# A change to a kernel

A Trainium2 kernel in Tile. Each change is traced through the code before it is run; then its result is given, and at the end why.

## The inputs

From the reference program:

~~~python
D_MODEL = 1024
BATCH = 1
SEQ = 512
DEPTH = 1
HEAD_DIM = 64
ROPE_DIM = HEAD_DIM // 4
ROPE_THETA = 500000.0
NORM_EPS = 1e-6
ATTN_SCALE = HEAD_DIM ** -0.5
NSA_HEADS = 8
NSA_GROUPS = 2
NSA_REP = NSA_HEADS // NSA_GROUPS
CMP_LEN = 32
CMP_STRIDE = 16
CMP_HIDDEN = 256
SEL_BLOCK = 64
SEL_TOPN = 8
WINDOW = 512
WIN_QBLOCK = 128
NSA_QCHUNK = 64
MOBA_HEADS = 8
MOBA_BLOCK = 256
MOBA_TOPK = 3
MOBA_QCHUNK = 16
PAD_MULT = 256
D_FF = ((-(-8 * D_MODEL // 3)) + 255) // 256 * 256
PLE_DIM = 256
IN_SPLITS = ((NSA_HEADS * HEAD_DIM,) + (NSA_GROUPS * HEAD_DIM,) * 6 + (3 * NSA_HEADS,)
             + (MOBA_HEADS * HEAD_DIM,) * 3 + (D_MODEL, D_MODEL))
IN_COLS = sum(IN_SPLITS)
IN_CUTS = tuple(int(c) for c in np.cumsum(IN_SPLITS)[:-1])
kernel_name = 'hybrid_nsa_moba_swiglu_ple'
_drawn_inputs = setup_inputs
def setup_inputs(seed: int = 0) -> dict:
    key = jax.random.key(seed)
    ks = jax.random.split(key, 25)
    def normal(k, shape, scale):
        return jax.random.normal(k, shape, jnp.float32) * scale
    def gain(k, n):
        return 1.0 + 0.1 * jax.random.normal(k, (DEPTH, n), jnp.float32)
    L, dh = DEPTH, HEAD_DIM
    nsa_w, moba_w = NSA_HEADS * dh, MOBA_HEADS * dh
    return {
        'x': normal(ks[0], (BATCH, SEQ, D_MODEL), 1.0),
        'p': normal(ks[1], (DEPTH, BATCH, SEQ, PLE_DIM), 1.0),
        'positions': jnp.tile(jnp.arange(SEQ, dtype=jnp.int32)[None, :], (BATCH, 1)),
        'g_mix': gain(ks[2], D_MODEL),
        'w_in': normal(ks[3], (L, D_MODEL, IN_COLS), D_MODEL ** -0.5),
        'nsa_q_gain': gain(ks[4], dh),
        'nsa_kc_gain': gain(ks[5], dh),
        'nsa_ks_gain': gain(ks[6], dh),
        'nsa_kw_gain': gain(ks[7], dh),
        'nsa_pe_k': normal(ks[8], (L, CMP_LEN, dh), 0.1),
        'nsa_pe_v': normal(ks[9], (L, CMP_LEN, dh), 0.1),
        'nsa_ck_w1': normal(ks[10], (L, CMP_LEN * dh, CMP_HIDDEN), (CMP_LEN * dh) ** -0.5),
        'nsa_ck_w2': normal(ks[11], (L, CMP_HIDDEN, dh), CMP_HIDDEN ** -0.5),
        'nsa_cv_w1': normal(ks[12], (L, CMP_LEN * dh, CMP_HIDDEN), (CMP_LEN * dh) ** -0.5),
        'nsa_cv_w2': normal(ks[13], (L, CMP_HIDDEN, dh), CMP_HIDDEN ** -0.5),
        'moba_q_gain': gain(ks[14], dh),
        'moba_k_gain': gain(ks[15], dh),
        'w_up_nsa': normal(ks[16], (L, nsa_w, D_MODEL), nsa_w ** -0.5),
        'w_up_moba': normal(ks[17], (L, moba_w, D_MODEL), moba_w ** -0.5),
        'w_out': normal(ks[18], (L, D_MODEL, D_MODEL), D_MODEL ** -0.5),
        'g_ffn': gain(ks[19], D_MODEL),
        'w_ffn_in': normal(ks[20], (L, D_MODEL, 2 * D_FF), D_MODEL ** -0.5),
        'w_ffn_out': normal(ks[21], (L, D_FF, D_MODEL), D_FF ** -0.5),
        'g_ple': gain(ks[22], D_MODEL),
        'w_ple_gate': normal(ks[23], (L, D_MODEL, D_MODEL), D_MODEL ** -0.5),
        'w_ple_proj': normal(ks[24], (L, PLE_DIM, D_MODEL), PLE_DIM ** -0.5),
    }
def setup_inputs(seed=0):
    import zlib
    import numpy as np
    out = dict(_drawn_inputs(seed))
    spreads = {}
    factors = {'nsa_q_gain': 7.878,
     'nsa_kc_gain': 8.0,
     'nsa_ks_gain': 8.0,
     'nsa_kw_gain': 8.0,
     'nsa_pe_k': 8.0,
     'nsa_pe_v': 4.021,
     'moba_q_gain': 7.311,
     'moba_k_gain': 7.804,
     'g_ple': 3.466}
    for name, (base, spread) in spreads.items():
        noise = np.random.default_rng([zlib.crc32(name.encode()), seed]).standard_normal(out[name].shape)
        drawn = base * np.exp(spread * noise) if base else spread * noise
        out[name] = __import__('jax').numpy.asarray(drawn.astype(out[name].dtype))
    for name, factor in factors.items():
        out[name] = (out[name] * factor).astype(out[name].dtype)
    return out
~~~

## The kernel

This version passes the check below. Parts that the changes do not touch are left out, as marked.

~~~python
from contextlib import ExitStack, nullcontext
import numpy as np
import concourse.bass as bass
import concourse.tile as tile
from concourse import mybir
from concourse._compat import with_exitstack
from concourse.masks import make_identity
F32 = mybir.dt.float32
F32R = mybir.dt.float32r
I32 = mybir.dt.int32
AF = mybir.ActivationFunctionType
OP = mybir.AluOpType
AX = mybir.AxisListType
PSUM = bass.MemoryType.PSUM
S = 512
D = 1024
KT = D // 128
QT = S // 128
DH = 64
# ... lines 20 to 26 stand in the diff
CH = 256
BIG = 1.0e30
WARM = 10
BIG_BUFS = 33
FILL_RATE = (0.95, 0.65, 80)
BEFORE_UM = 3
SCALE = "vvva"
INV_FREQ = [float.fromhex(v) for v in (
    "0x1.0000000000000p+0", "0x1.8d275e0000000p-3", "0x1.3411900000000p-5", "0x1.ddee9c0000000p-8",
    "0x1.72ba440000000p-10", "0x1.1f91f00000000p-12", "0x1.be21880000000p-15", "0x1.5a0f4e0000000p-17")]
def split_two_pi():
    from fractions import Fraction
    rest = Fraction(6283185307179586476925286766559, 10 ** 30)
    parts = []
    for _ in range(6):
        e = 0
        while rest * 2 ** e < 32:
            e += 1
        q = int(rest * 2 ** e)
        parts.append(float(Fraction(q, 2 ** e)))
        rest -= Fraction(q, 2 ** e)
    return parts
# ... lines 49 to 76 stand in the diff
            self.nc.vector.tensor_sub(l[:, a:b], t[:, a:b], h[:, a:b].bitcast(F32))
            yield
    def split(self, upto):
        while self.n_split < min(upto, len(self.units)):
            run(self.parts())
    def ahead(self):
        self.split(self.n_get + 2)
    def get(self, key):
        i = self.n_get
        assert self.units[i][0] == key, (self.units[i][0], key)
        self.n_get += 1
        self.split(i + self.depth)
        self.load(i + 6)
        return self.done.pop(i)
def run(gen):
    for _ in gen:
        pass
def weave(main, side, ratio=1.0, later=None, turn=0):
    acc, alive = 0.0, True
    for n, _ in enumerate(main):
        acc += ratio if later is None or n < turn else later
        while acc >= 1.0 and alive:
            acc -= 1.0
            try:
                next(side)
            except StopIteration:
                alive = False
        yield
    if alive:
        yield from side
def delay(gen, n):
    for _ in range(n):
        yield
    yield from gen
def chain(*gens):
    for g in gens:
        yield from g
def ordered(pattern, **gens):
    for c in pattern:
        if c != ".":
            next(gens[c], None)
        yield
    for g in gens.values():
        run(g)
def steps(gen, n):
    for _ in range(n):
        next(gen, None)
class Slabs:
    def __init__(self, make, name, dt=F32R):
        self.make, self.name, self.dt, self.tiles = make, name, dt, {}
    def tile(self, i):
        if i not in self.tiles:
            self.tiles[i] = self.make(f"{self.name}{i}", self.dt)
        return self.tiles[i]
    def __getitem__(self, k):
        return self.tile(k // 2)[:, k % 2, :]
@with_exitstack
def hybrid_kernel(ctx: ExitStack, tc: tile.TileContext, a, out):
    nc = tc.nc
    cp = ctx.enter_context(tc.tile_pool(name="cp", bufs=1))
    big = ctx.enter_context(tc.tile_pool(name="big", bufs=BIG_BUFS))
    wp = ctx.enter_context(tc.tile_pool(name="wp", bufs=3))
    pp = ctx.enter_context(tc.tile_pool(name="pp", bufs=3))
    sp = ctx.enter_context(tc.tile_pool(name="sp", bufs=5))
    ps = ctx.enter_context(tc.tile_pool(name="ps", bufs=1, space=PSUM))
# ... lines 142 to 147 stand in the diff
        return t.rearrange("p a b -> p (a b)")
    def slabs(name, dt=F32R):
        return Slabs(t4, name, dt)
    def t2(name, dt=F32):
        return sp.tile([128, 512], dt, name=name, tag="t2")
    def t5(name, dt=F32):
        return pp.tile([128, 1280], dt, name=name, tag="t5")
    def bank(name, tag, dt=F32):
        return ps.tile([128, 512], dt, name=name, tag=tag, bufs=2)
    def four(name, tags):
        return [bank(f"{name}{t}", tags[t // 2]) for t in range(QT)]
    def small(name, shape, dt=F32, bufs=2):
        return sp.tile(shape, dt, name=name, tag=name.rstrip("0123456789_"), bufs=bufs)
    def mixed(*names):
        for i in range(4):
            for nm in names:
                yield (nm, i), a[nm][i], {"cb": 512, "cc": 560}.get(nm, 1024)
    units = [*mixed("qm")]
    units += [(("kvc", i), a["kvc"][i], 1024) for i in range(2)]
    units += [*mixed("km", "k1"), *mixed("cb"), *mixed("v1", "qn"), *mixed("cc"), *mixed("vm")]
# ... lines 168 to 183 stand in the diff
    gv = cp.tile([128, 3, KT], F32, name="gv")
    A.dma_start(gv, a["gv"])
    pos_i = cp.tile([128, 5], I32, name="pos_i")
    A.dma_start(pos_i, a["pos"])
    xin = slabs("xin", F32)
    xh, xl = slabs("xh"), slabs("xl")
    def norm_split(src, gain, h, l):
        return (A.activation(h, src, AF.Copy, scale=gain).ins,
                V.scalar_tensor_tensor(l, src, gain, h.bitcast(F32), op0=OP.mult, op1=OP.subtract).ins)
    ssum = cp.tile([128, 512], F32, name="ssum")
    def add_square(src, first):
        if first:
            A.activation(ssum, src, AF.Square)
        else:
            q = t2("sqx")
            A.activation(q, src, AF.Square)
            G.tensor_tensor(ssum, ssum, q, op=OP.add)
    ones = cp.tile([128, 128], F32, name="ones")
    V.memset(ones, 1.0)
    wb = bank("warm", "v")
    for _ in range(WARM):
        T.matmul(wb[:, 0:128], ones, ones, start=True, stop=True)
    for kt in range(KT):
        nc.sync.dma_start(xin[kt], a["xT"][kt])
        if kt in (0, 3, 5):
            W.load(W.n_raw + 1)
    first = W.parts()
    next(first)
    for kt in range(KT):
        in_order = norm_split(xin[kt], gv[:, 0, kt:kt + 1], xh[kt], xl[kt])
        if kt == 0:
            with tc.issue_after(in_order[0]):
                next(first)
    xn = [t4(f"xn{tt}", F32) for tt in range(QT)]
    sq = cp.tile([128, QT], F32, name="sq")
    for tt in range(QT):
        nc.sync.dma_start(flat(xn[tt]), a["xN"][tt])
        A.activation(flat(xn[tt]), flat(xn[tt]), AF.Square, accum_out=sq[:, tt:tt + 1])
    hg = cp.tile([128, 6, 16], F32, name="hg")
    nc.sync.dma_start(hg, a["hg"].rearrange("(o h) d -> o h d", o=1).broadcast_to([128, 6, 16]))
    kg = cp.tile([128, 6], F32, name="kg")
    nc.sync.dma_start(kg[0:64], a["hgT"])
    pe = cp.tile([128, 2, 16], F32, name="pe")
    nc.sync.dma_start(pe, a["pe"])
    ident = cp.tile([128, 128], F32, name="ident")
    make_identity(nc, ident)
    identr = cp.tile([128, 128], F32R, name="identr")
    V.tensor_copy(identr, ident)
    pos_sum = cp.tile([64, 64], F32, name="pos_sum")
    V.tensor_copy(pos_sum, ident[0:64, 0:64])
    G.affine_select(pos_sum, pos_sum, pattern=[[0, 64]], base=-31, channel_multiplier=1,
                    compare_op=OP.not_equal, fill=1.0)
    half_neg = cp.tile([128, 32], F32, name="half_neg")
# ... lines 237 to 246 left out
        G.affine_select(t, t, pattern=[[128, t.shape[1]], [-16, NCMP]], base=-31, channel_multiplier=1,
                        compare_op=OP.is_ge, fill=f)
    cs2 = cp.tile([128, 5, 16], F32, name="cs2")
    sn2 = cp.tile([128, 5, 16], F32, name="sn2")
    def rope_tables():
# ... lines 252 to 267 left out
        ab = small("rb_", [128, 5, 8], bufs=1)
# ... lines 269 to 274 left out
    def rms_stats(name, tags="ss", sums=None):
        if sums is None:
            sums = bank(name + "b", tags[0])[:, :QT]
            for i in range(QT):
                T.matmul(sums[:, i:i + 1], ssum[:, i * 128:(i + 1) * 128], ones[:, 0:1], start=True, stop=True)
        ms = small("ms_", [128, QT])
        V.tensor_scalar(ms, sums, 1.0 / D, EPS, op0=OP.mult, op1=OP.add)
        rn = cp.tile([128, QT], F32, name=name + "rn")
        G.tensor_tensor(rn, ms, half_neg[:, :QT], op=OP.pow)
        rhn = cp.tile([128, QT], F32, name=name + "rh")
        V.tensor_scalar(rhn, rn, 0.5, None, op0=OP.mult)
        c = bank(name + "c", tags[1])
        dg = t2("dg")
        for i in range(QT):
            V.tensor_scalar(dg[:, i * 128:(i + 1) * 128], ident, rhn[:, i:i + 1], None, op0=OP.mult)
            T.matmul(c[:, i * 128:(i + 1) * 128], ones, dg[:, i * 128:(i + 1) * 128], start=True, stop=True)
        rb = cp.tile([128, 512], F32, name="rb", tag="rb", bufs=1)
        V.tensor_copy(rb, c)
        return rb, rn, rhn
    def natural(nm, n, banks):
        for u in range(4):
            wh, wl = W.get((nm, u))
            for tt in range(QT):
                sl = slice(tt * 128, (tt + 1) * 128)
                for j in range(2):
                    kt = 2 * u + j
                    h, l = xh[kt], xl[kt]
                    mh, ml = wh[:, j * n:(j + 1) * n], wl[:, j * n:(j + 1) * n]
# ... lines 303 to 308 left out
    def tmm(o, wh, wl, j, h, l, start, stop):
        sl = slice(j * 128, (j + 1) * 128)
        with tc.issue_after(anchors[-1]) if anchors else nullcontext():
            T.matmul(o, wh[:, sl], h, start=start, stop=False)
            T.matmul(o, wh[:, sl], l, start=False, stop=False)
            T.matmul(o, wl[:, sl], h, start=False, stop=stop)
    def ttile(key, o):
        wh, wl = W.get(key)
        for kt in range(KT):
            tmm(o, wh, wl, kt, xh[kt], xl[kt], kt == 0, kt == KT - 1)
            yield
    def head_norm(srcs, nh, np_, groups, rn=None, tt0=0, tables=None):
# ... lines 321 to 325 left out
        for g in groups:
# ... lines 327 to 330 left out
            ss, f = (small(nm, [128, 16])[p, :w] for nm in ("ss_", "hf_"))
# ... lines 332 to 362 left out
    tts = lambda tt: slice(tt * 128, (tt + 1) * 128)
    def split_turned(src, hl, gain):
        g = None if gain is None else gain[src[1]]
        x, hi, lo = src[0], hl[src[1]], hl[slice(64, 128) if src[1].start == 0 else slice(0, 64)]
# ... lines 367 to 402 left out
    nat = natural("qm", 512, qm_b)
# ... lines 404 to 410 left out
    G.affine_select(kgs, kgs, pattern=[[0, 6]], base=-16, channel_multiplier=1, compare_op=OP.is_ge, fill=1.0)
# ... lines 412 to 414 left out
    V.tensor_tensor(r20, rn0, rn0, op=OP.mult)
# ... lines 416 to 426 left out
    QM, KM, QN = slabs("QM"), slabs("KM"), slabs("QN")
# ... lines 428 to 448 left out
        V.scalar_tensor_tensor(kt_, o, 2.0, rb0, op0=OP.mult, op1=OP.mult)
# ... lines 450 to 472 left out
    def kv_chunk(banks, i, gi, tag):
        W.ahead()
        for tt in range(QT):
# ... lines 476 to 483 left out
        e, raw = (t2(nm).rearrange("p (k n) -> p k n", k=QT) for nm in ("kve", "kvr"))
        for tt in range(QT):
# ... lines 486 to 495 left out
    def hidden(nm, tag):
        o = bank(nm + "hid", tag)
        for u in range(4):
            wh, wl = W.get((nm + "1", u))
# ... lines 500 to 521 left out
    def cmp_kv(i, nm, tag):
# ... lines 523 to 526 left out
        th = t2("cth")[:, :128]
# ... lines 528 to 530 left out
        bv = th.rearrange("p (m c) -> p m c", m=2)
# ... lines 532 to 565 left out
    def cmp_scores():
        cd = t4("CD", F32)
        for half in range(2):
# ... lines 569 to 589 left out
            sv = s.rearrange("p (q h) -> p q h", q=2)
# ... lines 591 to 603 left out
    def beside(nat, ahead, after, side, wait):
        side = delay(side, wait)
# ... lines 606 to 621 left out
    side = ordered("fk.h.kh.c.hckh.c.c", f=finish(rest[1:]), h=heads(km_t, KM, "a", kg[:, 5:6]), c=cmp_kv(0, "k", "a"), k=kn)
# ... lines 623 to 626 left out
    side = ordered("ff", f=finish(rest))
# ... lines 628 to 631 left out
    side = ordered("khkhchch.c......kss.ss.ss.s.s", c=cmp_kv(1, "v", "a"), h=qn_h, k=kn, s=cmp_scores())
# ... lines 633 to 642 left out
    marks = []
    mark = cp.tile([128, 24], F32, name="mark")
    P_OFF = [0, 128, 384, 768]
    def attention(jobs):
# ... lines 647 to 649 left out
        def score(job, st, qts):
            b = bank("sb", "s")
            off = 0
            for qt in qts:
# ... lines 654 to 660 left out
                V.tensor_tensor_reduce(out=p, in0=o, in1=big_mask[:, 512 - n:512], op0=OP.add, op1=OP.min,
                                       scale=1.0, scalar=3.0e38, accum_out=st["m"][:, qt:qt + 1])
# ... lines 663 to 677 left out
        def turn(job, st, kbs):
            b = bank("pt", "b")
            off = 0
            for kb in kbs:
                st["off", kb] = off
                for qt in range(kb, QT):
                    last = T.transpose(b[:, off:off + 128],
# ... lines 685 to 696 left out
        def apply(job, st, kb):
# ... lines 698 to 700 left out
            cols = slice(st["off", kb], st["off", kb] + S - kb * 128)
# ... lines 702 to 711 left out
        for i in range(len(jobs) + 2):
# ... lines 713 to 736 left out
            if prev:
                turn(*prev, (1, 3))
                yield
                turn(*prev, (2,))
                apply(*prev, 0)
                yield
                apply(*prev, 1)
                apply(*prev, 3)
                yield
            old, prev = prev, cur
        anchors.clear()
    YM, YN = [slabs("YMh"), slabs("YMl")], [slabs("YNh"), slabs("YNl")]
    def k_of(src, name, j):
        return lambda: swap(src(), name, A), lambda: (src()[:, j, :], swaps[name][:, j, :])
    jobs = []
    for h in range(8):
        i, hh = divmod(h, 4)
        prep, k = k_of(lambda h=h: KM.tile(h // 2), f"M{h // 2}", h % 2)
        jobs.append(dict(h=h, first=True, last=True, q=QM[h], prep=prep, k=k, dst=YM, gate=None, cmp=None,
                         v=lambda kb, i=i, hh=hh: VM[i][kb // 2][:, kb % 2, hh]))
    for h in range(8):
        g = h // 4
        for kind in range(2):
            prep, k = k_of(lambda kind=kind: KN[kind], f"N{kind}", g)
            jobs.append(dict(h=h, first=kind == 0, last=kind == 1, q=QN[h], prep=prep, k=k, dst=YN,
                             gate=ginv[:, :, 3 * h + 1 + kind], cmp=(VC[:, h, :], g),
                             v=lambda kb, kind=kind, g=g: VN[kind][:, kb, g, :]))
    def up(nm, Y, done):
        for i in range(4):
            wh, wl = W.get((nm, i))
            os = []
            for j in range(2):
                o = bank(nm + "o", "a")
                os.append(o)
                for kt in range(4):
                    tmm(o, wh, wl, j * 4 + kt, Y[0][kt], Y[1][kt], kt == 0, kt == 3)
                    yield
                done(2 * i + j, o)
    def up_moba_done(o, b):
        t = GT[8 + o]
        V.scalar_tensor_tensor(t, t, 1.0, b, op0=OP.add, op1=OP.mult)
    VMt = [[t4(f"VM{i}{k}") for k in range(2)] for i in range(2)]
    VM = [[flat(VMt[i][k]).rearrange("p (k h d) -> p k h d", k=2, d=128) for k in range(2)] for i in range(2)]
    vm_b = four("vm", "sv")
    nat = natural("vm", 512, vm_b)
    att = attention(jobs)
    for n in range(16):
        next(nat)
        next(side, None)
        if n >= 12:
            tt = n - 12
# ... lines 788 to 809 stand in the diff
        V.scalar_tensor_tensor(ta, ta, 1.0, b, op0=OP.add, op1=OP.mult)
        G.tensor_tensor(ta, ta, tb, op=OP.add)
        A.activation(MH[o], ta, AF.Copy)
        V.tensor_sub(ML[o], ta, MH[o].bitcast(F32))
    for i in range(4):
        wh, wl = W.get(("un", i))
        os = [bank("uno", "ab"[j]) for j in range(2)]
        for kts in ((range(3), range(3, 4)) if i == 0 else (range(4),)):
            for j in range(2):
                for kt in kts:
# ... lines 820 to 851 stand in the diff
        j = len(ops[nm])
        h, l = (flat(t4(f"{nm}{x}{j}")) for x in "hl")
        c = cols(j)
# ... lines 855 to 976 stand in the diff
    def nat(w):
        n = w.shape[1]
        return f(w.reshape(4, 2, 128, n).transpose(0, 2, 1, 3).reshape(4, 128, 2 * n))
    def tra(w):
        k, m = w.shape
        return f(w.reshape(k // 128, 128, m // 128, 128).transpose(2, 1, 0, 3).reshape(m // 128, 128, k))
    def grp(t, n):
        m, p, k = t.shape
# ... lines 985 to 992 stand in the diff
    hg = np.concatenate([i[n] for n in ("nsa_q_gain", "nsa_kc_gain", "nsa_ks_gain", "nsa_kw_gain",
                                        "moba_q_gain", "moba_k_gain")], axis=0)
    def pet(p):
        return p[0].reshape(16, 2, DH).transpose(1, 2, 0).reshape(128, 16)
    return dict(
        xT=f(i["x"][0].T.reshape(KT, 128, S)),
        xN=f(i["x"][0].reshape(QT, 128, D)),
        pT=f(i["p"][0, 0].T.reshape(2, 128, S)),
        pos=f(pos5),
        gv=f(np.stack([i[n][0].reshape(KT, 128).T for n in ("g_mix", "g_ffn", "g_ple")], axis=1)),
        hg=f(hg[:, 0:16]),
        hgT=f(hg.T),
        pe=f(np.stack([pet(i["nsa_pe_k"]), pet(i["nsa_pe_v"])], axis=1)),
        qn=nat(w[:, 0:512]),
        kvc=tra(w[:, 512:768]),
        cb=nat(w[:, 768:1024]),
        cc=nat(w[:, 1024:1304]),
        qm=nat(w[:, 1304:1816]),
        km=nat(w[:, 1816:2328]),
        vm=nat(w[:, 2328:2840]),
        ga=tra(w[:, g0:g0 + 2048]),
        k1=f(i["nsa_ck_w1"][0].reshape(4, 4, 128, CH).transpose(0, 2, 1, 3).reshape(4, 128, 4 * CH)),
        v1=f(i["nsa_cv_w1"][0].reshape(4, 4, 128, CH).transpose(0, 2, 1, 3).reshape(4, 128, 4 * CH)),
# ... lines 1016 to 1026 stand in the diff
    from concourse.bass_utils import run_bass_kernel_spmd
    arrays = layout({k: np.asarray(v) for k, v in inputs.items()})
# ... lines 1029 to 1037 stand in the diff
~~~

## The check

Each version is built for the chip and then run in the instruction-level simulator with its race detector on. The run must end, and the outputs must be finite and agree with the reference within bounds. A version can fail by a data race, a semaphore race, a deadlock, NaN or inf, wrong values, a read of memory that it has not written, or a refusal by the build. The simulator fills memory that was never written with NaN and refuses most reads of bytes that still belong to an earlier tile. Tile gives a tile its slot at its first write; tiles of one tag take their slots in the order in which the code first writes them, while other ready work may be reordered; a deadlock over slots is found when the kernel is built.

## Change 1, to the kernel above

~~~diff
--- before.py
+++ after.py
@@ -20,7 +20,10 @@
 DFF = 2816
 NF = DFF // 128
 HF = NF // 2
-FQ = 4 * HF * 128
+FQ = HF * 512
+NP = NF // 2
+IQ = NP * 1024
+I_SUMS = [(i * 2048, min(IQ, (i + 1) * 2048)) for i in range(6)]
 F_ORDER = ("f11", "f12", "fs2", "fs1", "fs3", "fs4", "f22")
 EPS = 1e-6
 NCMP = 32
@@ -49,28 +52,43 @@
 class Weights:
     def __init__(self, nc, pool, units):
         self.nc, self.pool, self.units = nc, pool, units
-        self.raw, self.done = {}, {}
+        self.raw, self.done, self.kept = {}, {}, {}
         self.n_raw = self.n_split = self.n_get = 0
         self.depth = 2
     def load(self, upto):
         while self.n_raw < min(upto, len(self.units)):
             i = self.n_raw
-            src, n = self.units[i][1], self.units[i][2]
-            t = self.pool.tile([128, 1024], F32, name=f"wr{i}", tag="wr", bufs=3)
+            self.n_raw += 1
+            key, src, n, how = self.unit(i)
+            if src is None:
+                continue
+            make = self.other if how.get("keep") else self.raw_tile
+            t = make(f"wr{i}")
             for a, b in self.pieces(i, n):
                 self.nc.sync.dma_start(t[:, a:b], src[:, a:b])
             self.raw[i] = t
-            self.n_raw += 1
+    def unit(self, i):
+        u = self.units[i]
+        return u if len(u) == 4 else (*u, {})
+    def raw_tile(self, name):
+        return self.pool.tile([128, 1024], F32, name=name, tag="wr", bufs=3)
+    def half_tiles(self, i):
+        return [self.pool.tile([128, 1024], F32R, name=f"w{x}{i}", tag=f"w{x}", bufs=4) for x in "hl"]
     def pieces(self, i, n):
         return [(0, n // 2), (n // 2, n)] if i == 0 else [(0, n)]
     def parts(self):
         i = self.n_split
         self.load(i + 1)
         self.n_split += 1
-        n = self.units[i][2]
-        t = self.raw.pop(i)
-        h = self.pool.tile([128, 1024], F32R, name=f"wh{i}", tag="wh", bufs=4)
-        l = self.pool.tile([128, 1024], F32R, name=f"wl{i}", tag="wl", bufs=4)
+        key, src, n, how = self.unit(i)
+        if src is None:
+            t, more = (self.kept.pop(k) for k in how["sum"])
+            self.nc.vector.tensor_tensor(t[:, :n], t[:, :n], more[:, :n], op=OP.add)
+        else:
+            t = self.raw.pop(i)
+        if how.get("keep"):
+            self.kept[key] = t
+        h, l = how["tiles"](i) if "tiles" in how else self.half_tiles(i)
         self.done[i] = (h, l)
         for a, b in self.pieces(i, n):
             self.nc.scalar.activation(h[:, a:b], t[:, a:b], AF.Copy)
@@ -142,6 +160,8 @@
     dp = ctx.enter_context(tc.tile_pool(name="dp", bufs=1, space=bass.MemoryType.DRAM))
     V, A, G, T = nc.vector, nc.scalar, nc.gpsimd, nc.tensor
     fs = {nm: dp.tile([128, FQ], F32, name=nm) for nm in ("fs1", "fs2", "fs3", "fs4")}
+    gs = {nm: dp.tile([128, IQ], F32, name=nm) for nm in ("gs1", "gs3")}
+    ppd = [dp.tile([128, D], F32, name=f"ppd{i}") for i in range(QT)]
     def t4(name, dt=F32R):
         return big.tile([128, 2, 512], dt, name=name, tag="t4")
     def flat(t):
@@ -168,16 +188,26 @@
     units += [(("ga", i), a["ga"][i], 1024) for i in (*range(8, 16), *range(BEFORE_UM))]
     units += [(("um", i), a["um"][i], 1024) for i in range(4)]
     units += [(("ga", i), a["ga"][i], 1024) for i in range(BEFORE_UM, 8)]
-    for nm, c in (("un", 4), ("wo", 8), ("fi", 44)):
-        units += [((nm, i), a[nm][i], 1024) for i in range(c)]
+    units += [(("un", i), a["un"][i], 1024) for i in range(4)]
+    units += [((f"wo{n}", i), a[f"wo{n}"][i], 1024) for n in range(2) for i in range(3)]
+    units += [((f"wo{n}", 3), a[f"wo{n}"][3], 1024) for n in range(2)]
+    units += [(("pj", i), a["pj"][i], 1024) for i in range(2)]
+    for p in range(NP):
+        for nm, src in (("g11", a["g11"]), ("s1", gs["gs1"]), ("s2", ("s1", "g11")), ("g12", a["g12"]),
+                        ("s3", gs["gs3"]), ("s4", ("s2", "g12")), ("g22", a["g22"])):
+            if isinstance(src, tuple):
+                units.append(((nm, p), None, 1024, dict(sum=[(k, p) for k in src], keep=nm == "s2")))
+            else:
+                units.append(((nm, p), src[:, p * 1024:(p + 1) * 1024], 1024, dict(keep=nm in ("g11", "s1", "g12"))))
     for nm in F_ORDER:
         src = fs[nm] if nm in fs else a[nm]
         for i in range(6):
             n = 1024 if i < 5 else FQ - 5120
             units.append(((nm, i), src[:, i * 1024:i * 1024 + n], n))
-    units += [(("pj", i), a["pj"][i], 1024) for i in range(2)]
-    units += [(("pg", i), a["pg"][i], 1024) for i in range(8)]
+    more_halves = dict(tiles=lambda i: [flat(t4(f"w{x}{i}")) for x in "hl"])
+    units += [((f"pg{n}", i), a[f"pg{n}"][i], 1024, more_halves if n == 0 else {}) for n in range(2) for i in range(4)]
     W = Weights(nc, wp, units)
+    W.other = lambda name: t5(name)[:, :1024]
     warm = cp.tile([128, 1], F32, name="warm")
     V.memset(warm, 0.0)
     A.activation(warm, warm, AF.Sin)
@@ -788,22 +818,33 @@
             for i in range(2):
                 put_v(vm_b[tt][:, i * 256:(i + 1) * 256], rn0[:, tt:tt + 1], VM[i][tt // 2][:, tt % 2])
     run(nat)
-    def weight_sums():
-        def parts(dst, src, **kw):
-            for i in range(4):
-                c = slice(i * HF * 128, (i + 1) * HF * 128)
-                with tc.issue_after(marks[-1]):
-                    G.dma_start(fs[dst][:, c], (fs[src] if src in fs else a[src])[:, c], **kw)
-                yield
-        for dst, base in (("fs1", "f21"), ("fs3", "f21"), ("fs2", "f11"), ("fs4", "f12")):
-            yield from parts(dst, base)
-        for dst, more in (("fs1", "f22"), ("fs3", "f11"), ("fs2", "fs1"), ("fs4", "fs2")):
-            yield from parts(dst, more, accum_op=OP.add)
+    def transfer(dst, src, **kw):
+        with tc.issue_after(marks[-1]):
+            G.dma_start(dst, src, **kw)
+    def in_sums():
+        for c0, c1 in I_SUMS:
+            c = slice(c0, c1)
+            for dst in ("gs1", "gs3"):
+                transfer(gs[dst][:, c], a["g21"][:, c])
+                yield
+            for dst, more in (("gs1", "g22"), ("gs3", "g11")):
+                transfer(gs[dst][:, c], a[more][:, c], accum_op=OP.add)
+                yield
+    def out_sums():
+        parts = [slice(i * HF * 128, (i + 1) * HF * 128) for i in range(4)]
+        for dst, base in (("fs1", "f21"), ("fs2", "f11"), ("fs3", "f21"), ("fs4", "f12")):
+            for c in parts:
+                transfer(fs[dst][:, c], a[base][:, c])
+                yield
+        for dst, more in (("fs1", "f22"), ("fs2", "fs1"), ("fs3", "f11"), ("fs4", "fs2")):
+            for c in parts:
+                transfer(fs[dst][:, c], (fs[more] if more in fs else a[more])[:, c], accum_op=OP.add)
+                yield
     fill = chain(gates(8, 16), gates(0, BEFORE_UM), up("um", YM, up_moba_done), gates(BEFORE_UM, 8))
     steps(fill, 4)
     steps(att, 1)
     steps(fill, 4)
-    run(weave(weave(weave(att, fill, *FILL_RATE), side, 0.2), delay(weight_sums(), 8), 0.2))
+    run(weave(weave(weave(att, fill, *FILL_RATE), side, 0.2), delay(in_sums(), 6), 0.2))
     MH, ML = slabs("MH"), slabs("ML")
     def up_nsa_done(o, b):
         ta, tb = GT[o], GT[8 + o]
@@ -820,32 +861,101 @@
                     tmm(os[j], wh, wl, j * 4 + kt, YN[0][kt], YN[1][kt], kt == 0, kt == 3)
         for j in range(2):
             up_nsa_done(2 * i + j, os[j])
-    X2 = slabs("X2", F32)
-    for i in range(4):
-        nc.sync.dma_start(X2.tile(i), a["xT"][2 * i:2 * i + 2].rearrange("k p t -> p k t"))
-    xh, xl = slabs("x2h"), slabs("x2l")
-    def residual(o, b, scale, gi):
-        t = X2[o]
-        V.scalar_tensor_tensor(t, b, scale, t, op0=OP.mult, op1=OP.add)
-        norm_split(t, gv[:, gi, o:o + 1], xh[o], xl[o])
-        add_square(t, o == 0)
-    w01 = [W.get(("wo", o)) for o in range(2)]
-    b01 = [bank("wob", "sv"[o]) for o in range(2)]
-    for kts in (range(6), range(6, 8)):
-        for o in range(2):
-            for kt in kts:
-                tmm(b01[o], *w01[o], kt, MH[kt], ML[kt], kt == 0, kt == 7)
-    for o in range(2):
-        residual(o, b01[o], 0.5, 1)
-    for o in range(2, 8):
-        wh, wl = W.get(("wo", o))
-        b = bank("wob", "ab"[o % 2])
-        for kt in range(8):
-            tmm(b, wh, wl, kt, MH[kt], ML[kt], kt == 0, kt == 7)
-        residual(o, b, 0.5, 1)
+    X2 = [flat(t4(f"X2{tt}", F32)) for tt in range(QT)]
+    for tt in range(QT):
+        nc.sync.dma_start(X2[tt], a["xN"][tt])
+    seen = set()
+    def mm(o, b, sth, stl, mh, ml, stop):
+        T.matmul(o, sth, mh, start=b.name not in seen, stop=False, skip_group_check=True)
+        seen.add(b.name)
+        T.matmul(o, sth, ml, start=False, stop=False, skip_group_check=True)
+        T.matmul(o, stl, mh, start=False, stop=stop, skip_group_check=True)
+    def normed(c, name):
+        ss, rn = (small(f"{nm}_", [128, 2]) for nm in ("xs", "xr"))
+        xs = [flat(t4(f"{name}{tt}", F32)) for tt in (2 * c, 2 * c + 1)]
+        for i in range(2):
+            A.activation(xs[i], X2[2 * c + i], AF.Square, accum_out=ss[:, i:i + 1])
+        V.tensor_scalar(ss, ss, 1.0 / D, EPS, op0=OP.mult, op1=OP.add)
+        G.tensor_tensor(rn, ss, half_neg[:, :2], op=OP.pow)
+        for i in range(2):
+            A.activation(xs[i], X2[2 * c + i], AF.Copy, scale=rn[:, i:i + 1])
+        return xs
+    def turned_x(xs, tag, put):
+        for u in range(4):
+            b = bank("tx", tag)
+            for j in range(2):
+                for i in range(2):
+                    T.transpose(b[:, j * 256 + i * 128:j * 256 + i * 128 + 128],
+                                xs[i][:, (2 * u + j) * 128:(2 * u + j) * 128 + 128], ident)
+            for j in range(2):
+                put(2 * u + j, b[:, j * 256:j * 256 + 256])
+    wob = [four("wo0", "sv"), four("wo1", "ab")]
+    def wo_part(n, u, w, tt):
+        for j in range(2):
+            kt = 2 * u + j
+            mh, ml = (x[:, j * 512:(j + 1) * 512] for x in w)
+            mm(wob[n][tt], wob[n][tt], MH[kt][:, tts(tt)], ML[kt][:, tts(tt)], mh, ml, kt == 7)
+    for n in range(2):
+        for u in range(3):
+            w = W.get((f"wo{n}", u))
+            for tt in range(QT):
+                wo_part(n, u, w, tt)
+    w3 = [W.get((f"wo{n}", 3)) for n in range(2)]
+    B = [[flat(t4(f"B{k}{c}", F32)) for c in range(2)] for k in range(2)]
+    op = {}
+    def split_x(nm, src):
+        h, l = op[nm] = [flat(t4(f"x{nm}{x}")) for x in "hl"]
+        A.activation(h, src, AF.Copy)
+        V.tensor_sub(l, src, h.bitcast(F32))
+    def put_b(c):
+        def put(kt, src):
+            A.activation(B[kt // 4][c][:, kt % 4 * 256:kt % 4 * 256 + 256], src, AF.Copy, scale=gv[:, 1, kt:kt + 1])
+        return put
+    xs = [None, None]
+    for tt in range(QT):
+        for n in range(2):
+            wo_part(n, 3, w3[n], tt)
+        for n in range(2):
+            x = X2[tt][:, n * 512:(n + 1) * 512]
+            V.scalar_tensor_tensor(x, wob[n][tt], 0.5, x, op0=OP.mult, op1=OP.add)
+        if tt % 2:
+            xs[tt // 2] = normed(tt // 2, "xs")
+    turned_x(xs[0], "b", put_b(0))
+    split_x("11", B[0][0])
+    split_x("21", B[1][0])
+    pin = t4("pin", F32)
+    nc.sync.dma_start(pin, a["pT"].rearrange("k p t -> p k t"))
+    PIh, PIl = t4("PIh"), t4("PIl")
+    A.activation(PIh, pin, AF.Copy)
+    V.tensor_sub(PIl, pin, PIh.bitcast(F32))
+    def pj_part(n):
+        w = W.get(("pj", n))
+        for tt in range(QT):
+            b = bank("pjb", "va"[tt % 2])
+            for kt in range(2):
+                mh, ml = (x[:, kt * 512:(kt + 1) * 512] for x in w)
+                mm(b, b, PIh[:, kt, tts(tt)], PIl[:, kt, tts(tt)], mh, ml, kt == 1)
+            t = t2("pps")
+            A.activation(t, b, AF.Copy)
+            nc.sync.dma_start(ppd[tt][:, n * 512:(n + 1) * 512], t)
+    pj_part(0)
+    pj_part(1)
+    turned_x(xs[1], "b", put_b(1))
+    t1x, t2x = (flat(t4(f"x{nm}", F32)) for nm in ("t1", "t2"))
+    V.tensor_tensor(t1x, B[0][0], B[0][1], op=OP.subtract)
+    split_x("t1", t1x)
+    V.tensor_tensor(B[0][1], B[1][1], B[0][1], op=OP.subtract)
+    V.scalar_tensor_tensor(t2x, B[0][0], -1.0, B[0][1], op0=OP.mult, op1=OP.subtract)
+    split_x("t2", t2x)
+    split_x("t3", B[0][1])
+    split_x("22", B[1][1])
+    V.scalar_tensor_tensor(B[1][0], t2x, -1.0, B[1][0], op0=OP.mult, op1=OP.subtract)
+    split_x("t4", B[1][0])
     HB = {}
-    for nm in ("11", "12", "21", "22"):
-        HB[nm] = [t4(f"H{nm}{j}", F32).rearrange("p a b -> p (a b)") for j in range(3)]
+    def hb(c, j):
+        if (c, j) not in HB:
+            HB[c, j] = flat(t4(f"H{c}{j}", F32))
+        return HB[c, j]
     cols = lambda j: slice(0, 1024 if j < 2 else (HF - 8) * 256)
     ops = {nm: [] for nm in F_ORDER}
     def split_op(nm, src):
@@ -855,122 +965,146 @@
         A.activation(h[:, c], src[:, c], AF.Copy)
         V.tensor_sub(l[:, c], src[:, c], h[:, c].bitcast(F32))
         ops[nm].append((h, l))
-    def combos(j):
+    def in_product(key, p, b, nm):
+        w = W.get((key, p))
+        h, l = op[nm]
+        for q in range(2):
+            for kt in range(4):
+                wh, wl = (x[:, (q * 4 + kt) * 128:(q * 4 + kt) * 128 + 128] for x in w)
+                xh, xl = (x[:, kt * 256:kt * 256 + 256] for x in (h, l))
+                o = b[:, q * 256:q * 256 + 256]
+                T.matmul(o, wh, xh, start=b.name not in seen, stop=False, skip_group_check=True)
+                seen.add(b.name)
+                T.matmul(o, wh, xl, start=False, stop=False, skip_group_check=True)
+                T.matmul(o, wl, xh, start=False, stop=kt == 3, skip_group_check=True)
+    def copied(b, name):
+        t = t2(name)
+        A.activation(t, b, AF.Copy)
+        return t
+    def gated(g, b):
+        th = t2("th")
+        V.tensor_tensor(g, g, b, op=OP.add)
+        A.activation(th, g, AF.Tanh, scale=0.5)
+        V.scalar_tensor_tensor(g, th, 1.0, g, op0=OP.add, op1=OP.mult)
+    def put_h(c, p, z, u):
+        if p == 5:
+            for q in range(2):
+                V.tensor_tensor(hb(f"{q + 1}{c}", 2)[:, 512:768], z[:, q * 256:q * 256 + 256], u[:, q * 256:q * 256 + 256], op=OP.mult)
+        else:
+            r, kt = divmod(2 * (p if p < 5 else p - 6), 10)
+            r = p // 6
+            V.tensor_tensor(hb(f"{r + 1}{c}", kt // 4)[:, kt % 4 * 256:kt % 4 * 256 + 512], z, u, op=OP.mult)
+    sums = out_sums()
+    mark2 = cp.tile([128, NP], F32, name="mark2")
+    for p in range(NP):
+        X, Y, Z = bank("fx", "s"), bank("fy", "v"), bank("fz", "a")
+        in_product("g11", p, X, "11")
+        gl = copied(X, "gl")
+        in_product("s1", p, Z, "t1")
+        uh = copied(Z, "uh")
+        in_product("s2", p, X, "t2")
+        gh = copied(X, "gh")
+        in_product("g12", p, Y, "21")
+        gated(gl, Y)
+        in_product("s3", p, X, "t3")
+        V.tensor_tensor(uh, X, uh, op=OP.add)
+        in_product("s4", p, Z, "22")
+        gated(gh, Z)
+        put_h(2, p, gh, uh)
+        in_product("g22", p, X, "t4")
+        put_h(1, p, gl, X)
+        marks.append(G.tensor_copy(mark2[:, p:p + 1], gh[:, 0:1]).ins)
+        steps(sums, 4)
+        if p in (1, 3, 5):
+            split_op("f11", hb("11", p // 2))
+        if p in (7, 9, 10):
+            split_op("f12", hb("21", (p - 6) // 2))
+    run(sums)
+    T1, T2 = {}, {}
+    def first(j):
         c = cols(j)
-        b11, b12, b21, b22 = (HB[nm][j][:, c] for nm in ("11", "12", "21", "22"))
-        t1, t2_ = (flat(t4(f"T{x}{j}", F32)) for x in "12")
-        def first():
-            V.tensor_tensor(t1[:, c], b11, b12, op=OP.subtract)
-            V.tensor_tensor(b12, b22, b12, op=OP.subtract)
-            V.scalar_tensor_tensor(t2_[:, c], b11, -1.0, b12, op0=OP.mult, op1=OP.subtract)
-            split_op("fs2", t2_)
-        def last():
-            V.scalar_tensor_tensor(b21, t2_[:, c], -1.0, b21, op0=OP.mult, op1=OP.subtract)
-        return first, last, t1
-    for m in range(NF):
-        bg, bu = bank("fg", "a"), bank("fu", "b")
-        if m == 0:
-            w0 = W.get(("fi", 0))
-            w1 = W.get(("fi", 1))
-            for kt in range(7):
-                tmm(bg, *w0, kt, xh[kt], xl[kt], kt == 0, False)
-            for kt in range(7):
-                tmm(bu, *w1, kt, xh[kt], xl[kt], kt == 0, False)
-            tmm(bg, *w0, 7, xh[7], xl[7], False, True)
-            tmm(bu, *w1, 7, xh[7], xl[7], False, True)
-            rb1, _, _ = rms_stats("st1")
-        else:
-            for b, i in ((bg, 0), (bu, 1)):
-                wh, wl = W.get(("fi", 2 * m + i))
-                for kt in range(KT):
-                    tmm(b, wh, wl, kt, xh[kt], xl[kt], kt == 0, kt == KT - 1)
-        zg, th, u = t2("zg"), t2("th"), t2("u")
-        V.tensor_tensor(zg, bg, rb1, op=OP.mult)
-        A.activation(th, zg, AF.Tanh)
-        V.scalar_tensor_tensor(u, bu, 2.0, rb1, op0=OP.mult, op1=OP.mult)
-        V.scalar_tensor_tensor(zg, th, 1.0, zg, op0=OP.add, op1=OP.mult)
-        r, kt = divmod(m, HF)
-        j, k = divmod(kt, 4)
-        for c in range(2):
-            t = slice(c * 256, (c + 1) * 256)
-            G.tensor_tensor(HB[f"{r + 1}{c + 1}"][j][:, k * 256:(k + 1) * 256], zg[:, t], u[:, t], op=OP.mult)
-        if k == 3 or kt == HF - 1:
-            split_op(("f11", "f12")[r], HB[f"{r + 1}1"][j])
-    more = [combos(j) for j in range(3)]
-    prepare = [lambda j=j: more[j][0]() for j in range(3)]
-    prepare += [lambda j=j: split_op("fs1", more[j][2]) for j in range(3)]
-    prepare += [lambda j=j: split_op("fs3", HB["12"][j]) for j in range(3)]
-    prepare += [lambda j=j: split_op("fs4", HB["22"][j]) for j in range(3)]
-    prepare += [more[j][1] for j in range(3)]
-    prepare += [lambda j=j: split_op("f22", HB["21"][j]) for j in range(3)]
+        b11, b12, b22 = (hb(nm, j)[:, c] for nm in ("11", "12", "22"))
+        T1[j], T2[j] = (flat(t4(f"T{x}{j}", F32)) for x in "12")
+        V.tensor_tensor(T1[j][:, c], b11, b12, op=OP.subtract)
+        V.tensor_tensor(b12, b22, b12, op=OP.subtract)
+        V.scalar_tensor_tensor(T2[j][:, c], b11, -1.0, b12, op0=OP.mult, op1=OP.subtract)
+        split_op("fs2", T2[j])
+    def last(j):
+        b21 = hb("21", j)[:, cols(j)]
+        V.scalar_tensor_tensor(b21, T2[j][:, cols(j)], -1.0, b21, op0=OP.mult, op1=OP.subtract)
+    prepare = [lambda j=j: first(j) for j in range(3)]
+    prepare += [lambda j=j: split_op("fs1", T1[j]) for j in range(3)]
+    prepare += [lambda j=j: split_op("fs3", hb("12", j)) for j in range(3)]
+    prepare += [lambda j=j: split_op("fs4", hb("22", j)) for j in range(3)]
+    prepare += [lambda j=j: last(j) for j in range(3)]
+    prepare += [lambda j=j: split_op("f22", hb("21", j)) for j in range(3)]
     FX, FY, FZ = ([bank(f"f{t}{i}", t) for i in range(2)] for t in "sva")
-    seen = set()
     def product(nm, banks):
-        w = None
-        for n in range(4 * HF):
-            o, kt = divmod(n, HF)
-            if n % 8 == 0:
-                w = W.get((nm, n // 8))
-                if n and prepare:
-                    prepare.pop(0)()
-            b = banks[o // 2]
-            h, l = (t[:, kt % 4 * 256:kt % 4 * 256 + 256] for t in ops[nm][kt // 4])
-            c = b[:, o % 2 * 256:o % 2 * 256 + 256]
-            wh, wl = (t[:, n % 8 * 128:n % 8 * 128 + 128] for t in w)
-            for i, (x, y) in enumerate(((wh, h), (wh, l), (wl, h))):
-                T.matmul(c, x, y, start=b.name not in seen, stop=kt == HF - 1 and i == 2, skip_group_check=True)
-                seen.add(b.name)
-    def add_to(row, hi, banks, op):
-        for i in range(2):
-            t = X2.tile(2 * row + i)[:, :, 256 * hi:256 * hi + 256]
-            V.tensor_tensor(t, t, banks[i].rearrange("p (o t) -> p o t", o=2), op=op)
-    xh, xl = slabs("x3h"), slabs("x3l")
-    def row_done(row):
-        for o in range(4 * row, 4 * row + 4):
-            norm_split(X2[o], gv[:, 2, o:o + 1], xh[o], xl[o])
-            add_square(X2[o], o == 0)
+        for u in range(6):
+            w = W.get((nm, u))
+            if u and prepare:
+                prepare.pop(0)()
+            for j in range(2 if u < 5 else 1):
+                kt = 2 * u + j
+                mh, ml = (x[:, j * 512:(j + 1) * 512] for x in w)
+                for t in range(2):
+                    h, l = (x[:, kt % 4 * 256 + t * 128:kt % 4 * 256 + t * 128 + 128] for x in ops[nm][kt // 4])
+                    mm(banks[t], banks[t], h, l, mh, ml, kt == HF - 1)
+    def add_to(row, c, banks, scale):
+        for t in range(2):
+            x = X2[2 * c + t][:, row * 512:(row + 1) * 512]
+            V.scalar_tensor_tensor(x, banks[t], scale, x, op0=OP.mult, op1=OP.add)
+    X3h, X3l = ([[flat(t4(f"x3{x}{c}{k}")) for k in range(2)] for c in range(2)] for x in "hl")
+    def put_x3(c):
+        def put(kt, src):
+            s_ = slice(kt % 4 * 256, kt % 4 * 256 + 256)
+            h, l = X3h[c][kt // 4][:, s_], X3l[c][kt // 4][:, s_]
+            A.activation(h, src, AF.Copy, scale=gv[:, 2, kt:kt + 1])
+            V.scalar_tensor_tensor(l, src, gv[:, 2, kt:kt + 1], h.bitcast(F32), op0=OP.mult, op1=OP.subtract)
+        return put
     product("f11", FX)
-    add_to(0, 0, FX, OP.add)
+    add_to(0, 0, FX, -0.5)
     product("f12", FY)
-    add_to(0, 0, FY, OP.add)
+    add_to(0, 0, FY, -0.5)
     product("fs2", FX)
-    add_to(0, 1, FX, OP.add)
+    add_to(0, 1, FX, -0.5)
     product("fs1", FZ)
-    add_to(1, 1, FZ, OP.subtract)
+    add_to(1, 1, FZ, 0.5)
     product("fs3", FX)
-    add_to(1, 1, FX, OP.subtract)
+    add_to(1, 1, FX, 0.5)
     product("fs4", FZ)
-    add_to(0, 1, FZ, OP.add)
-    row_done(0)
+    add_to(0, 1, FZ, -0.5)
+    x3 = normed(1, "x3s")
     product("f22", FX)
-    add_to(1, 0, FX, OP.subtract)
-    row_done(1)
-    pin = t5("pin")[:, :1024].rearrange("p (k t) -> p k t", k=2)
-    nc.sync.dma_start(pin, a["pT"].rearrange("k p t -> p k t"))
-    PIh, PIl = t4("PIh"), t4("PIl")
-    A.activation(PIh, pin, AF.Copy)
-    V.tensor_sub(PIl, pin, PIh.bitcast(F32))
-    PP = slabs("PP", F32)
-    for i in range(2):
-        wh, wl = W.get(("pj", i))
-        for j in range(4):
-            b = bank("pjb", "bv"[j % 2])
-            for kt in range(2):
-                tmm(b, wh, wl, 2 * j + kt, PIh[:, kt, :], PIl[:, kt, :], kt == 0, kt == 1)
-            A.activation(PP[4 * i + j], b, AF.Copy)
-    rb2, _, _ = rms_stats("st2")
-    for o in range(8):
-        wh, wl = W.get(("pg", o))
-        b = bank("pgb", "ab"[o % 2])
-        z, y = t2("pz"), t2("po")
-        for c in ([slice(0, 512)] if o < 7 else [slice(0, 256), slice(256, 512)]):
-            for kt in range(KT):
-                tmm(b[:, c], wh, wl, kt, xh[kt][:, c], xl[kt][:, c], kt == 0, kt == KT - 1)
-            V.tensor_tensor(z[:, c], b[:, c], rb2[:, c], op=OP.mult)
-            A.activation(z[:, c], z[:, c], AF.Tanh)
-            V.scalar_tensor_tensor(z[:, c], z[:, c], 1.0, PP[o][:, c], op0=OP.add, op1=OP.mult)
-            V.scalar_tensor_tensor(y[:, c], z[:, c], 0.5, X2[o][:, c], op0=OP.mult, op1=OP.add)
-            nc.sync.dma_start(out[o][:, c], y[:, c])
+    turned_x(x3, "b", put_x3(1))
+    add_to(1, 0, FX, 0.5)
+    PP = [flat(t4(f"PP{tt}", F32)) for tt in range(QT)]
+    for tt in (2, 3, 0, 1):
+        nc.sync.dma_start(PP[tt], ppd[tt])
+    wg = {}
+    for c in (1, 0):
+        for n in range(2):
+            bs = [bank("pgb", "va"[n]) for _ in range(2)]
+            for u in range(4):
+                if c == 1:
+                    wg[n, u] = W.get((f"pg{n}", u))
+            for t in range(2):
+                tt = 2 * c + t
+                parts = [slice(0, 512)] if (c, n, t) != (0, 1, 1) else [slice(0, 256), slice(256, 512)]
+                z, y = t2("pz"), t2("po")
+                for s_ in parts:
+                    for kt in range(KT):
+                        mh, ml = (x[:, kt % 2 * 512 + s_.start:kt % 2 * 512 + s_.stop] for x in wg[n, kt // 2])
+                        k_ = slice(kt % 4 * 256 + t * 128, kt % 4 * 256 + t * 128 + 128)
+                        mm(bs[t][:, s_], bs[t], X3h[c][kt // 4][:, k_], X3l[c][kt // 4][:, k_], mh, ml, kt == 7)
+                    o = slice(n * 512 + s_.start, n * 512 + s_.stop)
+                    A.activation(z[:, s_], bs[t][:, s_], AF.Tanh, scale=0.5)
+                    V.scalar_tensor_tensor(z[:, s_], z[:, s_], 1.0, PP[tt][:, o], op0=OP.add, op1=OP.mult)
+                    V.scalar_tensor_tensor(y[:, s_], z[:, s_], 0.5, X2[tt][:, o], op0=OP.mult, op1=OP.add)
+                    nc.sync.dma_start(out[tts(tt), o], y[:, s_])
+        if c == 1:
+            x3 = normed(0, "x3s")
+            turned_x(x3, "b", put_x3(0))
 def layout(i):
     f = lambda t: np.ascontiguousarray(t)
     c = f
@@ -985,8 +1119,9 @@
         return f(t.reshape(m // n, n, p, k).transpose(0, 2, 1, 3).reshape(m // n, p, n * k))
     w = i["w_in"][0]
     g0 = 1304 + 1536
-    fi = tra(i["w_ffn_in"][0])
-    fo = i["w_ffn_out"][0].reshape(2, HF, 128, 2, 4, 128)
+    fi = i["w_ffn_in"][0].reshape(2, 4, 128, 2, NP, 2, 128)
+    fo = i["w_ffn_out"][0].reshape(NF, 128, 2, 512)
+    fo = fo[[*range(11), *range(12, 22), 11]].reshape(2, HF, 128, 2, 512)
     pos = i["positions"][0]
     cend = np.minimum(np.arange(NCMP) * 16 + 31, S - 1)
     pos5 = np.concatenate([pos.reshape(QT, 128).T, np.tile(pos[cend], 4)[:, None]], axis=1)
@@ -1016,11 +1151,11 @@
         w2=f(np.stack([i[n][0].reshape(2, 128, DH) for n in ("nsa_ck_w2", "nsa_cv_w2")]).transpose(2, 0, 1, 3)),
         un=grp(tra(i["w_up_nsa"][0]), 2),
         um=grp(tra(i["w_up_moba"][0]), 2),
-        wo=tra(i["w_out"][0]),
-        fi=f(fi.reshape(2, NF, 128, D).transpose(1, 0, 2, 3).reshape(2 * NF, 128, D)),
-        **{f"f{r + 1}{k + 1}": f(fo[k, :, :, r].transpose(1, 2, 0, 3).reshape(128, FQ)) for r in range(2) for k in range(2)},
-        pj=grp(tra(i["w_ple_proj"][0]), 4),
-        pg=tra(i["w_ple_gate"][0]),
+        **{f"wo{n}": nat(i["w_out"][0][:, n * 512:(n + 1) * 512]) for n in range(2)},
+        **{f"g{r + 1}{k + 1}": f(fi[k, :, :, r].transpose(1, 2, 3, 0, 4).reshape(128, IQ)) for r in range(2) for k in range(2)},
+        **{f"f{r + 1}{k + 1}": f(fo[k, :, :, r].transpose(1, 0, 2).reshape(128, FQ)) for r in range(2) for k in range(2)},
+        pj=f(i["w_ple_proj"][0].reshape(2, 128, 2, 512).transpose(2, 1, 0, 3).reshape(2, 128, 1024)),
+        **{f"pg{n}": nat(i["w_ple_gate"][0][:, n * 512:(n + 1) * 512]) for n in range(2)},
     )
 def kernel(**inputs):
     import concourse.bacc as bacc
@@ -1029,9 +1164,8 @@
     nc = bacc.Bacc("TRN2", target_bir_lowering=False, num_devices=1, dynamic_dma_scratch_size=1024)
     args = {k: nc.dram_tensor(k, v.shape, mybir.dt.from_np(v.dtype), kind="ExternalInput").ap()
             for k, v in arrays.items()}
-    out = nc.dram_tensor("out", (KT, 128, S), F32, kind="ExternalOutput").ap()
+    out = nc.dram_tensor("out", (S, D), F32, kind="ExternalOutput").ap()
     with tile.TileContext(nc, schedule_with_timeline_sim=True) as tc:
         hybrid_kernel(tc, args, out)
     r = run_bass_kernel_spmd(nc, [arrays], core_ids=[0])
-    y = r.results[0]["out"].reshape(D, S).T
-    return np.ascontiguousarray(y).reshape(1, S, D)
+    return np.asarray(r.results[0]["out"]).reshape(1, S, D)
~~~

### Trace

1. The hunks in order.
   - Constants: `FQ` is still 5632; `NP=11`, `IQ=11264` and six `I_SUMS` ranges are new.
   - `Weights`: sum units, kept tiles in tag `t5` (3 slots), and optional `tiles`.
   - Pools: DRAM tiles `gs1`, `gs3` and `ppd`.
   - Units: `wo0/wo1`, `pj`, seven per pair `p`, then `pg0/pg1`, with `pg0` halves in tag `t4`.
   - DMA sums: `in_sums` (beside attention) and `out_sums` (inside the FFN loop).
   - Output projection: token-major, eight banks `wob`; `X2` is four `t4` tiles; `normed`, `turned_x`.
   - FFN input: seven products per pair with operands `op[...]` in `t4`, banks `fx/fy/fz`, results in `hb`.
   - FFN output and gate: token-major; `X3h/X3l`, `PP`, `pgb`; `out` is (512, 1024).
   - `layout`: `g..`, `f..`, `wo`, `pg` and `pj` reordered.

2. Unit order against gets. For each `p` the units are g11, s1, s2, g12, s3, s4, g22, and the loop calls `in_product` with the same keys in the same order. `wo0` 0-2, `wo1` 0-2, then both index 3 match as well. For s2, `self.kept.pop(k)` takes s1 and g11, both stored by earlier `parts`; s4 takes s2 and g12. Every name is written before it is popped.

3. Do the kept tiles fit three `t5` slots? Pair p holds g11, s1 and g12. g11 is free after the s2 split. The s1 storage lives on as s2 until s4. g11 of p+1 takes the first freed slot. s1 of p+1 waits for the split of s4, whose inputs were loaded earlier. No cycle is found here.

4. Are the DRAM sums recorded before their readers? `in_sums` runs out inside the weave. The last get there is `("ga",7)`, whose load lookahead stops near `wo0`, ahead of any gs read. `out_sums` has 16+16 transfers; four per pair emit all 32 by p=7, and no `fs` tile loads until f11 and f12 are under way. The readers therefore follow the writers in the trace.

5. Algebra. With t1=b11-b12, t3=b22-b12, t2=-b11-t3 and t4=-t2-b21, the gate row is C11=Q(g11)+Q(g12) and C12=X after s2 plus Z after s4. The up row comes out as minus C22 = X after s3 plus s1's product, and minus C21 = X after g22. So h is -2 times the true value, and `add_to` with -0.5 on row 0 and 0.5 on row 1 restores the sign. The flipped scales are consistent.

6. `layout`: `fi` reshapes to (2,4,128,2,11,2,128), and the transpose gives column p·1024+q·512+kt·128, which is what `in_product` slices. For `fo`, p=5 yields row tiles 10 and 11. Tile 10 goes to half 1 index 10 and tile 11 to half 2 index 10, matching `[*range(11), *range(12, 22), 11]`.

7. PSUM. Only the first matmul into X carries start; it clears the bits of its whole bank, so the q=1 columns are overwritten on first touch and later products add (the Trainium skill, PSUM page, on first_mm and zero regions). Does `b.name not in seen` distinguish pair 1's "fx" from pair 0's? The printed lines do not show how tile names are formed, so this stays open. Eight `wob` banks are 2 each of s, v, a and b, and `turned_x` takes "b" only after its holders are evacuated.

8. Slots of tag `t4`, with `BIG_BUFS = 33` unchanged. Each `flat(t4(...))` is 4096 bytes, one slot. Does the FFN input loop fit?
   - Held on entry: `X2` 4. `split_x` for 11, 21, t1, t2, t3, 22, t4 takes two each, 14. Total 18. `B`, `t1x`, `t2x`, `pin`, `PIh` and `PIl` have had their last use.
   - p=0: `hb("12",0)`, `hb("11",0)`: 20.
   - p=1: `split_op("f11", hb("11", 0))`: 22.
   - p=2: two hb with j=1: 24. p=3: split: 26. p=4: two hb with j=2: 28.
   - p=5: `hb(f"{q + 1}{c}", 2)` adds "22" and "21": 30. Split of f11 j=2: 32.
   - p=6: `put_h(2, ...)` adds `hb("22",0)`: 33. `put_h(1, ...)` needs `hb("21",0)`: 34.

9. Can something free a slot by then? All seven pairs of op tiles are read again at p=7 to p=10. The f11 halves are read in `product("f11", FX)`, after the loop. The hb tiles are read by `first`, `split_op` or `last`, and `X2` to the end. None of the 33 is released before p=10's matmuls.

10. The same count on the old code must be reconciled. There, at m=19, X2 4, x2h/x2l 8, HB 12, f11 6 and f12 4 make 34 as well. But only m=20 and m=21 still read x2h/x2l. Their matmuls need just banks, two each of "a" and "b", and m=19's banks are emptied into `t2` tiles, not `t4`. Those matmuls run ahead, eight slots come free, and the blocked write proceeds. The excess was therefore harmless there.

11. Does running ahead rescue the new loop? At p=6 the blocked write is `V.tensor_tensor(hb("21", 0)..., z, u)` with u = X, so bank fx of p=6 stays held. p=7 takes the other "s" bank. Its `put_h(2)` can write the existing "22",0, but its `put_h(1)` writes the same missing "21",0 and holds the second "s" bank. p=8's first product needs a bank of tag "s", and both are held. The products of p=8 to p=10 into X cannot start, the op tiles are not released, and the missing slot never comes. Later demand is larger still: f12 j=0 at p=7, hb j=1 at p=8 and f12 j=1 at p=9 bring the total to 40.

12. Remaining places. `pg0` halves add eight `t4` tiles and `X3h/X3l` eight more, after the op tiles are gone. `mark2` is 44 bytes per partition. `G.tensor_copy` reads SBUF `gh`, which is legal for GpSimd.

13. Weighing. The slot cycle between tag `t4` and PSUM tag "s" depends on no timing, because first writes of one tag follow code order. It should be met while the kernel is built, ahead of any value check. The open name question would come later. The forecast is a deadlock over slots.

Verdict before the run: it deadlocks (chance of passing: 7 in 100).

### Result

The version deadlocked.

~~~text
DeadlockException: Deadlock detected!
Tile H210_6324 (needed by I-6325, InstTensorTensor from kernel.py::996) is waiting for a slot of tag 't4' of pool 'big' (bufs=33); all of that tag's slots are held by H110_4904, H111_5376, H112_5848, H120_4872, H121_5344, H122_5816, H212_6085, H220_6292, H222_6052, X20_4201, X21_4202, X22_4203, X23_4204, f11h0_5144, f11h1_5616, f11h2_6092, f11l0_5145, f11l1_5617, f11l2_6093, x11h_4515, x11l_4516, x21h_4519, x21l_4520, x22h_4666, x22l_4667, xt1h_4652, xt1l_4653, xt2h_4658, xt2l_4659, xt3h_4662, xt3l_4663, xt4h_4671, xt4l_4672.
Tile fx_6568 (needed by I-6575, InstMatmult from kernel.py::976) is waiting for a slot of tag 's' of pool 'ps' (bufs=2); all of that tag's slots are held by fx_6096, fx_6331.
Tile wr142_7000 (needed by I-7001, InstDMACopy from kernel.py::68) is waiting for a slot of tag 'wr' of pool 'wp' (bufs=3); all of that tag's slots are held by wr130_6606, wr135_6770, wr137_6837.
Tile wh130_6730 (needed by I-6732, InstActivation from kernel.py::94) is waiting for a slot of tag 'wh' of pool 'wp' (bufs=4); all of that tag's slots are held by wh124_6528, wh126_6602, wh128_6666, wh129_6701.
Tile wr138_6869 (needed by I-6870, InstDMACopy from kernel.py::68) is waiting for a slot of tag 't5' of pool 'pp' (bufs=3); all of that tag's slots are held by wr131_6638, wr132_6670, wr134_6734.
If the tiles on a line above must be live at the same time, raise bufs= for their tag or give some of them another tag.
  line 1168, in kernel: with tile.TileContext(nc, schedule_with_timeline_sim=True) as tc:
~~~

## Trying a fix

Steps 8 to 11 found this fault. `H210_6324` is the 34th tile, refused by the 33 held in tag `t4`. Its multiply at line 996 is `put_h(1, ...)` of p=6; `fx_6096` and `fx_6331` hold both banks of tag `s`, so `fx_6568` waits at line 976. The in-loop `split_op` calls set it off.

~~~diff
--- before.py
+++ after.py
@@ -1016,8 +1016,10 @@
         marks.append(G.tensor_copy(mark2[:, p:p + 1], gh[:, 0:1]).ins)
         steps(sums, 4)
-        if p in (1, 3, 5):
-            split_op("f11", hb("11", p // 2))
-        if p in (7, 9, 10):
-            split_op("f12", hb("21", (p - 6) // 2))
+        if p == 1:
+            split_op("f11", hb("11", 0))
+    for j in (1, 2):
+        split_op("f11", hb("11", j))
+    for j in range(3):
+        split_op("f12", hb("21", j))
     run(sums)
     T1, T2 = {}, {}
~~~

The loop now peaks at 4 `X2`, 14 operand halves, 12 `hb` tiles and 2 halves of f11: 32 of 33 slots. The other ten halves come after every `hb` write, and the 14 operands free themselves without them. The product phase starts with 28 tiles, and its later splits wait only on earlier products. No space is added. Whether `b.name` is unique per tile, and wrong values or races never yet reached, are the remaining risk. Chance of passing: 82 in 100.

The patched version passed the check.

The run confirms that the slot cycle is gone and values agree, though not on a chip. The patch cures the fault by moving five of the six in-loop splits behind the loop. The forecast's "wait only on earlier products" is false: `first(1)` is emitted within `product("f11", FX)` and needs a slot that this product's own reads of f11 release.

## Why change 1 failed

The message gives the rule: a first write waits for a slot of its tag, and here that write also keeps its PSUM bank held. Before the change, the matmuls of m=20 and m=21 could still run and release `x2h`/`x2l` without a new `t4` slot, because the FFN input banks drained into `t2` tiles.

On a chip. The build stops while the instructions are being ordered, so no program exists and nothing reaches a chip.

The trace in hindsight. Steps 8 to 11 decided it and hold. The total of 40 in step 11 is the demand through p=9.

Step 7 left open whether `b.name` differs between pairs. The printed names carry separate numbers, and the patched version passes with that code unchanged. The same pass supports steps 3, 5 and 6 in the simulator. No second fault showed.

To carry over. When a rewrite changes which tiles of one pool tag live through a loop, count the live tiles at each loop trip against `bufs`. At the first excess, check whether the releasing reads can still run while the blocked write holds the tiles that it reads, PSUM banks among them.
